# A change to a kernel

A Trainium2 kernel in Tile. Each change is traced through the code before it is run; then its result is given, and at the end why.

## The inputs

From the reference program:

~~~python
D_MODEL = 1024
BATCH = 1
SEQ = 512
DEPTH = 1
GRID_W = 64
CTX_LEN = 256
N_MIXERS = 4
EPS = 1e-6
N_MOD = 6
FNET_GROUPS = 4
FNET_GROUP_DIM = D_MODEL // FNET_GROUPS
NA_HEADS = 16
NA_HEAD_DIM = D_MODEL // NA_HEADS
NA_WIN_ROWS = 8
NA_WIN_COLS = 16
SG_CHUNK = 128
SG_GROUPS = 4
SG_DIM = D_MODEL
SG_GROUP_DIM = SG_DIM // SG_GROUPS
ATT_HEADS = 16
ATT_KV_HEADS = 4
ATT_GROUP = ATT_HEADS // ATT_KV_HEADS
ATT_HEAD_DIM = D_MODEL // ATT_HEADS
ATT_Q_BLOCK = 128
ROPE_THETA = 10000.0
FFN_DIM = 2816
FFN_CONV = 3
MIX_WIDTH = D_MODEL
RWKV_WIDTH = MIX_WIDTH // 2
POOL_WIDTH = MIX_WIDTH - RWKV_WIDTH
HEAD_SIZE = 64
N_HEADS = RWKV_WIDTH // HEAD_SIZE
D_DECAY_LORA = max(32, int(round(1.8 * RWKV_WIDTH ** 0.5 / 32)) * 32)
D_AAA_LORA = max(32, int(round(1.8 * RWKV_WIDTH ** 0.5 / 32)) * 32)
D_GATE_LORA = max(32, int(round(0.6 * RWKV_WIDTH ** 0.8 / 32)) * 32)
POOL_WINDOWS = (2, 4, 8, 16)
N_POOL_GROUPS = len(POOL_WINDOWS)
RWKV_COLS = sum(SPLIT_SIZES[:6])
def setup_inputs(seed=0):
    out = dict(first_inputs(seed))
    for name, value in second_inputs(seed + 1).items():
        if name != "x":
            out[name + "_2"] = value
    return out
def setup_inputs(seed=0):
    import zlib
    import numpy as np
    out = dict(_drawn_inputs(seed))
    spreads = {}
    factors = {'b_mod': 4.217,
     'g_norm_mix': 8.0,
     'g_norm_ffn': 7.515,
     'b_ffn_conv': 38.191,
     'w_lora_up_2': 7.835,
     'a0_2': 4.908,
     'ln_b_2': 8.0,
     'k_k_2': 3.08}
    for name, (base, spread) in spreads.items():
        noise = np.random.default_rng([zlib.crc32(name.encode()), seed]).standard_normal(out[name].shape)
        drawn = base * np.exp(spread * noise) if base else spread * noise
        out[name] = jnp.asarray(drawn.astype(out[name].dtype))
    for name, factor in factors.items():
        out[name] = (out[name] * factor).astype(out[name].dtype)
    return out
~~~

## The kernel

This version passes the check below.

~~~python
import math
import numpy as np
import concourse.bass as bass
import concourse.tile as tile
from concourse import mybir
F32 = mybir.dt.float32
F32R = mybir.dt.float32r
F16 = mybir.dt.float16
AF = mybir.ActivationFunctionType
ALU = mybir.AluOpType
MULT, ADD, SUB = ALU.mult, ALU.add, ALU.subtract
P = 128
S = 512
D = 1024
KD = D // P
FF = 2816
NF = FF // P
THIRDS = ((0, 8), (8, 15), (15, 22))
NPAIR = 4
NCH = S // P
C0 = math.exp(-0.5)
FSCALE = 1.0 / math.sqrt(512.0 * 256.0)
_VEC = [
    ("c", 8), ("b_mod", 48), ("g_mix", 8), ("g_ffn", 8), ("cw0", 22), ("cw1", 22), ("cw2", 22), ("cb", 22),
    ("g_final", 8), ("n1", 8), ("nm", 8), ("n2", 8), ("nf", 8),
    ("mu_g0", 1), ("mu_g1", 1), ("mu_r", 4), ("mu_k", 4), ("mu_v", 4),
    ("w0", 4), ("a0", 4), ("k_k", 4), ("k_a", 4), ("r_k", 4), ("ln_w", 4), ("ln_b", 4), ("pool_scale", 4),
    ("eps", 1), ("gneps", 1), ("sgn", 1),
]
_OFF = {}
_n = 0
for _name, _w in _VEC:
    _OFF[_name] = (_n, _w)
    _n += _w
NV = _n
def _cols(v):
    return np.ascontiguousarray(np.reshape(v, (-1, P)).T)
def _blocks(w):
    k, m = w.shape
    return np.ascontiguousarray(w.reshape(k // P, P, m // P, P).transpose(2, 1, 0, 3)).reshape(m // P, P, k)
def _consts():
    f = np.float32
    l = np.arange(256)[:, None].astype(np.float64)
    kc = np.concatenate([np.arange(0, 257, 2), np.arange(1, 256, 2)])[None, :]
    ks = np.concatenate([np.arange(2, 256, 2), np.arange(1, 256, 2)])[None, :]
    cl = np.cos(2 * np.pi * l * kc / 512) * FSCALE
    sl = np.sin(2 * np.pi * l * ks / 512) * FSCALE
    d = np.arange(256)
    cd = np.cos(2 * np.pi * np.outer(d, d) / 256)
    sd = np.sin(2 * np.pi * np.outer(d, d) / 256)
    lmat = np.concatenate([cl, sl, cd, sd], axis=1).astype(f).reshape(2, P, 1024)
    i = np.arange(P)
    ident = np.eye(P)
    blk = (i[:, None] // 64 == i[None, :] // 64).astype(np.float64)
    strict = (i[:, None] < i[None, :]).astype(np.float64)
    incl = (i[:, None] <= i[None, :]).astype(np.float64)
    cnt = np.zeros((P, 64))
    for gi, win in enumerate((2, 4, 8, 16)):
        cnt[:, gi * 16:(gi + 1) * 16] = 1.0 / np.minimum(np.arange(1, 17), win)
    c32 = np.concatenate([ident, blk, strict, incl, cnt], axis=1).astype(f)
    m = []
    for lev in range(7):
        b = 1 << lev
        t, s = i[:, None], i[None, :]
        m.append(-((t // (2 * b) == s // (2 * b)) & ((t // b) % 2 == 1) & ((s // b) % 2 == 0)).astype(np.float64))
    m[0] = m[0].T
    c16 = np.concatenate(m + [ident], axis=1).astype(np.float16)
    return lmat, c32, c16
_VP = np.concatenate([np.r_[j * P + 64:j * P + P, j * P:j * P + 64] for j in range(NPAIR)])
def _layout(inp):
    a = {k: np.asarray(v) for k, v in inp.items()}
    f = np.float32
    x = a["x"][0]
    out = {}
    out["xT"] = np.ascontiguousarray(x.T).reshape(KD, P, S)
    rev = np.concatenate([[256], np.arange(511, 256, -1)])
    out["xab"] = np.concatenate([x[0:256].reshape(2, P, D), x[rev].reshape(2, P, D)], axis=0)
    mp = np.concatenate([np.r_[o1:o1 + 512, o0:o0 + 512] for o1, o0 in
                         ((1024, 0), (1536, 512), (2048, 2560), (4096, 4608), (3072, 3584), (5120, 5632))])
    out["w_mod"] = np.ascontiguousarray(a["w_mod"][0][:, mp].reshape(KD, P, 6, D).transpose(2, 0, 1, 3))
    def glu(g, u):
        return np.ascontiguousarray(np.stack([_blocks(g), _blocks(u)], axis=1))
    up = a["w_ffn_up"][0]
    out["gu0"] = glu(up[:, :FF], up[:, FF:])
    out["dn0"] = _blocks(a["w_ffn_down"][0])
    out["gu1"] = glu(a["ffn1_w_gate_2"][0], a["ffn1_w_up_2"][0])
    out["dn1"] = _blocks(a["ffn1_w_down_2"][0])
    out["gu2"] = glu(a["ffn2_w_gate_2"][0], a["ffn2_w_up_2"][0])
    out["dn2"] = _blocks(a["ffn2_w_down_2"][0])
    out["fnet"] = _blocks(a["w_fnet_out"][0])
    wo = a["w_out_2"][0]
    out["wout"] = _blocks(np.concatenate([wo[:512][_VP], wo[512:]], axis=0))
    w = a["w_in_2"][0]
    wv = w[:, 1024:1536][:, _VP]
    z64, z32 = np.zeros((D, 64), f), np.zeros((D, 32), f)
    parts = [w[:, 1536:1600], z64, w[:, 1600:1696], z32]
    for j in range(NPAIR):
        for b in (w[:, 512:1024], w[:, 0:512], wv):
            parts.append(b[:, j * P:(j + 1) * P])
    parts.append(w[:, 1696:2208])
    out["win"] = _blocks(np.concatenate(parts, axis=1))
    sm = np.zeros((P, 1536), f)
    sm[0:32, 0:512] = a["w_lora_up_2"][0]
    sm[32:64, 512:1024] = a["a_lora_up_2"][0]
    sm[0:96, 1024:1536] = a["g_lora_up_2"][0][:, _VP]
    out["small"] = sm
    out["wpool"] = np.ascontiguousarray(a["w_pool_2"][0].transpose(1, 0, 2)).reshape(P, 512)
    vec = np.zeros((P, NV), f)
    def put(name, v):
        o, n = _OFF[name]
        vec[:, o:o + n] = _cols(v)
    put("c", a["c"][0])
    put("b_mod", a["b_mod"][0][mp])
    put("g_mix", a["g_norm_mix"][0])
    put("g_ffn", a["g_norm_ffn"][0])
    for t in range(3):
        put("cw%d" % t, a["w_ffn_conv"][0, t])
    put("cb", a["b_ffn_conv"][0])
    put("g_final", a["g_final"])
    put("n1", a["ffn1_norm_2"][0])
    put("nm", a["mix_norm_2"][0])
    put("n2", a["ffn2_norm_2"][0])
    put("nf", a["final_norm_2"])
    mu = a["mu_shift_2"][0]
    z = np.zeros(64, f)
    put("mu_g0", np.concatenate([mu[1536:1600], z]))
    put("mu_g1", np.concatenate([mu[1600:1696], z[:32]]))
    put("mu_r", mu[0:512])
    put("mu_k", mu[512:1024])
    put("mu_v", mu[1024:1536][_VP])
    for n in ("w0", "a0", "k_k", "k_a", "r_k", "pool_scale"):
        put(n, a[n + "_2"][0].reshape(-1))
    for n in ("ln_w", "ln_b"):
        put(n, a[n + "_2"][0][_VP])
    put("eps", np.full(P, 1e-6, f))
    put("gneps", np.full(P, 64e-5, f))
    sg = np.ones(P, f)
    sg[0] = -1.0
    put("sgn", sg)
    out["vec"] = vec
    out["lmat"], out["c32"], out["c16"] = _consts()
    return out
def _build(nc, tc, A, outT, tap=None):
    PSUM = bass.MemoryType.PSUM
    V, SC, G, PE = nc.vector, nc.scalar, nc.gpsimd, nc.tensor
    if tap is None:
        def tap(name, ap):
            pass
    def tt(out, a, b, op, eng=V):
        eng.tensor_tensor(out=out, in0=a, in1=b, op=op)
    def stt(out, a, s, b, op0, op1):
        V.scalar_tensor_tensor(out=out, in0=a, scalar=s, in1=b, op0=op0, op1=op1)
    def act(out, a, func, scale=1.0, bias=0.0):
        SC.activation(out=out, in_=a, func=func, scale=scale, bias=bias)
    def pool(name, bufs=1, space=None):
        cm = tc.tile_pool(name=name, bufs=bufs) if space is None else tc.tile_pool(name=name, bufs=bufs, space=space)
        return cm, cm.__enter__()
    pp_cm, pp = pool("pp")
    wp_cm, wp = pool("wp", 3)
    vec = pp.tile([P, NV], F32, name="vec")
    nc.sync.dma_start(out=vec, in_=A["vec"])
    def vc(name, j=0, n=1):
        o, w = _OFF[name]
        return vec[:, o + j:o + j + n]
    h = [pp.tile([P, S], F32, name=f"h{k}") for k in range(KD)]
    xh = [pp.tile([P, S], F32R, name=f"xh{k}") for k in range(KD)]
    xl = [pp.tile([P, S], F32R, name=f"xl{k}") for k in range(KD)]
    ones = pp.tile([P, P], F32, name="ones")
    V.memset(ones, 1.0)
    R1 = pp.tile([P, S], F32, name="R1")
    st_acc = pp.tile([P, S], F32, name="st_acc")
    st_last = pp.tile([P, S], F32, name="st_last")
    def wsplit(raw, n):
        wh = wp.tile([P, 1024], F32R, tag="wh", name="wh")
        SC.copy(wh[:, :n], raw[:, :n])
        wl = wp.tile([P, 1024], F32R, tag="wl", name="wl")
        tt(wl[:, :n], raw[:, :n], wh[:, :n].bitcast(F32), SUB)
        return wh, wl
    def wload(ap, n):
        raw = wp.tile([P, 1024], F32, tag="raw", name="raw")
        nc.sync.dma_start(out=raw[:, :n], in_=ap)
        return wsplit(raw, n)
    def gemm(ps, w, ks, rh, rl, first, last, k0=0):
        wh, wl = w
        n = len(ks)
        for i, k in enumerate(ks):
            cs = slice((k0 + i) * P, (k0 + i + 1) * P)
            f, l = first and i == 0, last and i == n - 1
            PE.matmul(ps, wh[:, cs], rh[k], start=f, stop=False)
            PE.matmul(ps, wh[:, cs], rl[k], start=False, stop=False)
            PE.matmul(ps, wl[:, cs], rh[k], start=False, stop=l)
    def split(k, src, scale):
        act(xh[k], src, AF.Copy, scale=scale)
        stt(xl[k], src, scale, xh[k].bitcast(F32), MULT, SUB)
    class Stat:
        def __init__(self, pool, name, acc=None, last=None, n=S, bufs=2, tag="st_sq"):
            self.pool, self.name, self.i, self.n, self.bufs, self.tag = pool, name, 0, n, bufs, tag
            self.acc = pool.tile([P, n], F32, name=name + "_acc") if acc is None else acc
            self.last = pool.tile([P, n], F32, name=name + "_last") if last is None else last
        def add(self, src, scale=1.0):
            if self.i == 0:
                act(self.acc, src, AF.Square, scale=scale)
            elif self.i == KD - 1:
                act(self.last, src, AF.Square, scale=scale)
            else:
                sq = self.pool.tile([P, self.n], F32, tag=self.tag, name="sq", bufs=self.bufs)
                act(sq, src, AF.Square, scale=scale)
                tt(self.acc, self.acc, sq, ADD, eng=G)
            self.i += 1
        def sums(self, ps):
            PE.matmul(ps, ones, self.acc, start=True, stop=False)
            PE.matmul(ps, ones, self.last, start=False, stop=True)
            return ps
    def rstd(ps, out, scale=1.0 / D):
        act(out, ps, AF.Sqrt, scale=scale, bias=vc("eps"))
        V.reciprocal(out=out, in_=out)
    cact = pp.tile([P, 8], F32, name="cact")
    act(cact, vc("c", 0, 8), AF.Silu)
    warm = pp.tile([P, 1], F32, name="warm")
    act(warm, vc("eps"), AF.Sqrt)
    def mod_steps(ci, out, on_pool, accp, rawt, tmpt, bank):
        acc = accp.tile([P, D], F32, tag="macc", name=f"macc{ci}", bufs=2 if ci < 5 else 1)
        for k in range(KD):
            raw = rawt()
            nc.sync.dma_start(out=raw, in_=A["w_mod"][ci, k])
            if k == 0:
                act(acc, raw, AF.Copy, scale=cact[:, 0:1])
            elif on_pool:
                t = tmpt()
                act(t, raw, AF.Copy, scale=cact[:, k:k + 1])
                tt(acc, acc, t, ADD, eng=G)
            else:
                stt(acc, raw, cact[:, k:k + 1], acc, MULT, ADD)
            yield
        for hh in range(2):
            pm = bank("pm").rearrange("p (j n) -> p j n", j=4)
            for j in range(4):
                cs = slice((hh * 4 + j) * P, (hh * 4 + j + 1) * P)
                PE.matmul(pm[:, j, 0:96], acc[:, cs], ones[:, 0:96], start=True, stop=True)
            tt(out[:, hh * 4:hh * 4 + 4], pm[:, :, 0], vc("b_mod", ci * 8 + hh * 4, 4), ADD)
        yield
    def run(gen):
        for _ in gen:
            pass
    dp_cm, dp = pool("dp")
    dh = [dp.tile([P, S], F32R, name=f"dh{k}") for k in range(KD)]
    dl_ = [dp.tile([P, S], F32R, name=f"dl{k}") for k in range(KD)]
    modt = [pp.tile([P, 8], F32, name=f"mod{i}") for i in range(6)]
    gt1, sc2, sh2, gt2 = modt[2:]
    gs2 = pp.tile([P, 8], F32, name="gs2")
    ps_cm, psp = pool("ps0", 1, PSUM)
    def mmb(name="mm"):
        return psp.tile([P, S], F32, tag="mm", name=name, bufs=7)
    def auxb(name="aux"):
        return psp.tile([P, S], F32, tag="aux", name=name, bufs=1)
    sp_cm, sp = pool("sp")
    xab = [sp.tile([P, D], F32, name=f"xab{i}") for i in range(4)]
    for i in (0, 2, 1, 3):
        nc.sync.dma_start(out=xab[i], in_=A["xab"][i])
    lm = sp.tile([P, 2, 1024], F32, name="lm")
    for i in range(2):
        nc.sync.dma_start(out=lm[:, i, :], in_=A["lmat"][i])
    ssq = sp.tile([P, 4], F32, name="ssq")
    rs = sp.tile([P, 4], F32, name="rs")
    rsg = sp.tile([P, 1], F32, name="rsg")
    xe = [sp.tile([P, D], F32, name=f"xe{i}") for i in range(2)]
    xeo = sp.tile([P, D], F32, name="xeo")
    xo = [xab[0], xab[1]]
    def tbt():
        return sp.tile([P, D], F32, tag="tb", name="tb", bufs=2)
    for i in range(2):
        for q in (i, 2 + i):
            junk = tbt()
            SC.activation(out=junk, in_=xab[q], func=AF.Square, accum_out=ssq[:, q:q + 1])
        act(rs[:, i:4:2], ssq[:, i:4:2], AF.Sqrt, scale=1.0 / D, bias=vc("eps"))
        V.reciprocal(out=rs[:, i:4:2], in_=rs[:, i:4:2])
        tb = tbt()
        act(tb, xab[2 + i], AF.Copy, scale=rs[:, 2 + i:3 + i])
        stt(xe[i], xab[i], rs[:, i:i + 1], tb, MULT, ADD)
        if i == 0:
            tt(rsg, rs[:, 2:3], vc("sgn"), MULT)
            tb2 = tbt()
            act(tb2, xab[2], AF.Copy, scale=rsg)
            stt(xeo, xab[0], rs[:, 0:1], tb2, MULT, ADD)
        stt(xo[i], xab[i], rs[:, i:i + 1], tb, MULT, SUB)
    gs1 = sp.tile([P, 8], F32, name="gs1")
    def mod_in(ci, on_pool):
        return mod_steps(ci, modt[ci], on_pool, sp,
                         lambda: sp.tile([P, D], F32, tag="mraw", name="mraw", bufs=3), tbt, auxb)
    def mod_half(ci):
        run(mod_in(ci, False))
        stt(gs1[:, 4 * ci:4 * ci + 4], modt[ci][:, 0:4], 1.0, vc("g_mix", 4 * ci, 4), ADD, MULT)
    def ldft(ct):
        cs = slice(ct * P, (ct + 1) * P)
        ps = mmb("zps")
        for (a, b, l0) in ((0, 129, xe[0]), (129, 257, xeo)):
            PE.matmul(ps[:, a:b], l0[:, cs], lm[:, 0, a:b], start=True, stop=False)
            PE.matmul(ps[:, a:b], xe[1][:, cs], lm[:, 1, a:b], start=False, stop=True)
        PE.matmul(ps[:, 257:512], xo[0][:, cs], lm[:, 0, 257:512], start=True, stop=False)
        PE.matmul(ps[:, 257:512], xo[1][:, cs], lm[:, 1, 257:512], start=False, stop=True)
        return ps
    def zevac(ct, ps):
        z = sp.tile([P, S], F32, tag="Z", name="Z", bufs=4)
        act(z, ps, AF.Copy, scale=gs1[:, ct:ct + 1])
        stt(z[:, 0:1], modt[ct // 4][:, 4 + ct % 4:5 + ct % 4], 512.0 * FSCALE, z[:, 0:1], MULT, ADD)
        return z
    def ddft(ct, Z):
        t = ct % 2
        ps = mmb("gps")
        for u in range(2):
            PE.matmul(ps[:, 0:257], lm[:, u, 512 + t * P:512 + (t + 1) * P], Z[u][:, 0:257], start=u == 0, stop=u == 1)
        for u in range(2):
            PE.matmul(ps[:, 257:512], lm[:, u, 768 + t * P:768 + (t + 1) * P], Z[u][:, 257:512],
                      start=u == 0, stop=u == 1)
        gsn = sp.tile([P, 255], F32, tag="gsn", name="gsn", bufs=2)
        SC.copy(gsn, ps[:, 257:512])
        F = sp.tile([P, S], F32, tag="F", name="F", bufs=2)
        tt(F[:, 2:256:2], ps[:, 1:128], gsn[:, 0:127], SUB)
        tt(F[:, 510:256:-2], ps[:, 1:128], gsn[:, 0:127], ADD)
        tt(F[:, 1:256:2], ps[:, 129:257], gsn[:, 127:255], SUB)
        tt(F[:, 511:256:-2], ps[:, 129:257], gsn[:, 127:255], ADD)
        V.tensor_copy(F[:, 0:257:256], ps[:, 0:129:128])
        SC.copy(xh[ct], F)
        tt(xl[ct], F, xh[ct].bitcast(F32), SUB, eng=G)
        tap(f"F{ct}", F)
    for hf in range(2):
        lps = [ldft(4 * hf + c) for c in range(4)]
        mod_half(hf)
        for g in (2 * hf, 2 * hf + 1):
            Z = [zevac(2 * g + t, lps[2 * (g % 2) + t]) for t in range(2)]
            for t in range(2):
                ddft(2 * g + t, Z)
    def later():
        yield from mod_in(2, True)
        yield from mod_in(3, False)
        stt(gs2, sc2, 1.0, vc("g_ffn", 0, 8), ADD, MULT)
        yield from mod_in(4, True)
    lat = later()
    def adv(n):
        for _ in range(n):
            next(lat, None)
    for k in range(4):
        nc.sync.dma_start(out=h[k], in_=A["xT"][k])
    adv(5)
    st = Stat(sp, "s1", st_acc, st_last)
    for m in range(KD):
        w = wload(A["fnet"][m], 1024)
        if m < 4:
            nc.sync.dma_start(out=h[m + 4], in_=A["xT"][m + 4])
        ps = mmb("fps")
        gemm(ps, w, range(KD), xh, xl, True, True)
        adv(4)
        stt(h[m], ps, gt1[:, m:m + 1], h[m], MULT, ADD)
        st.add(h[m])
    adv(99)
    for m in range(KD):
        act(dh[m], h[m], AF.Copy, scale=gs2[:, m:m + 1])
        stt(dl_[m], h[m], gs2[:, m:m + 1], dh[m].bitcast(F32), MULT, SUB)
    sp_cm.__exit__(None, None, None)
    fp_cm, fp = pool("f0")
    Ra = fp.tile([P, S], F32, name="Ra")
    Rb = fp.tile([P, S], F32, name="Rb")
    def zmake():
        rstd(st.sums(auxb("s1")), Ra)
        for k in range(KD):
            zz = fp.tile([P, S], F32, tag="cv", name="zz", bufs=2)
            tt(zz, h[k], Ra, MULT)
            z2 = fp.tile([P, S], F32, tag="sl", name="z2", bufs=2)
            act(z2, zz, AF.Identity, scale=gs2[:, k:k + 1], bias=sh2[:, k:k + 1])
            SC.copy(xh[k], z2)
            tt(xl[k], z2, xh[k].bitcast(F32), SUB)
            tap(f"z{k}", z2)
    def ffn(fp, mmb, gu, dn, hidden, down_scale, post, late, first=None, halves=False):
        ring = {}
        def put(f, hm):
            hh = fp.tile([P, S], F32R, tag="hmh", name="hmh", bufs=11)
            SC.copy(hh, hm)
            hl = fp.tile([P, S], F32R, tag="hml", name="hml", bufs=11)
            tt(hl, hm, hh.bitcast(F32), SUB)
            ring[f] = (hh, hl)
        def emit_up(f):
            ws = [wload(A[gu][f, i], 1024) for i in range(2)]
            pss = [mmb(f"up{i}") for i in range(2)]
            if f == 0:
                for k in range(KD):
                    for i in range(2):
                        gemm(pss[i], ws[i], [k], xh, xl, k == 0, k == KD - 1, k0=k)
                late()
            else:
                for i in range(2):
                    gemm(pss[i], ws[i], range(KD), xh, xl, True, True)
            put(f, hidden(f, pss[0], pss[1]))
        nxt = 0 if first is None else first(put)
        for ti, (a, b) in enumerate(THIRDS):
            for f in range(nxt, min(b + 1, NF)):
                emit_up(f)
            nxt = min(b + 1, NF)
            lastt = ti == len(THIRDS) - 1
            for hv in range(2 if lastt and halves else 1):
                tok = slice(256 * hv, 256 * hv + 256) if lastt and halves else slice(0, S)
                rh = {f: ring[f][0][:, tok] for f in range(a, b)}
                rl = {f: ring[f][1][:, tok] for f in range(a, b)}
                for m in range(KD):
                    w = wload(A[dn][m, :, a * P:b * P], (b - a) * P)
                    ps = mmb("dps")[:, 0:tok.stop - tok.start]
                    gemm(ps, w, range(a, b), rh, rl, True, True)
                    stt(h[m][:, tok], ps, down_scale(m), h[m][:, tok], MULT, ADD)
                    if lastt:
                        post(m, tok)
    def conv_hidden(f, pg, pu):
        t = fp.tile([P, S], F32, tag="cv", name="cv", bufs=2)
        act(t, pg, AF.Identity, scale=vc("cw1", f), bias=vc("cb", f))
        stt(t[:, 1:S], pg[:, 0:S - 1], vc("cw0", f), t[:, 1:S], MULT, ADD)
        stt(t[:, 0:S - 1], pg[:, 1:S], vc("cw2", f), t[:, 0:S - 1], MULT, ADD)
        s = fp.tile([P, S], F32, tag="sl", name="sl", bufs=2)
        act(s, t, AF.Silu)
        hm = fp.tile([P, S], F32, tag="hm", name="hm", bufs=2)
        tt(hm, s, pu, MULT)
        next(mod5, None)
        return hm
    mod5 = mod_steps(5, gt2, False, fp, lambda: wp.tile([P, D], F32, tag="raw", name="mraw"), None, auxb)
    def first0(put):
        s2 = fp.tile([P, KD, 2], F32R, name="s2hl")
        SC.copy(s2[:, :, 0], sh2)
        tt(s2[:, :, 1], sh2, s2[:, :, 0].bitcast(F32), SUB)
        bsb = fp.tile([P, 4], F32, name="bsb")
        pss = {}
        bps = mmb("bps")
        for f in range(2):
            for i in range(2):
                w = wload(A["gu0"][f, i], 1024)
                j = 2 * f + i
                ps = pss[j] = mmb(f"fu{i}")
                gemm(ps, w, range(KD), dh, dl_, True, True)
                if j == 0:
                    zmake()
                for k in range(KD):
                    cs = slice(k * P, (k + 1) * P)
                    PE.matmul(bps[:, 4 * j:4 * j + 2], w[0][:, cs], s2[:, k, :], start=k == 0, stop=False)
                    PE.matmul(bps[:, 4 * j:4 * j + 2], w[1][:, cs], s2[:, k, :], start=False, stop=k == KD - 1)
        bv = bps[:, 0:16].rearrange("p (j n) -> p j n", n=4)
        b0 = fp.tile([P, 4], F32, name="b0")
        SC.copy(b0, bv[:, :, 0])
        tt(bsb, bv[:, :, 1], b0, ADD)
        for f in range(2):
            vv = []
            for i in range(2):
                t = fp.tile([P, S], F32, tag="uu", name="du", bufs=2)
                tt(t, pss[2 * f + i], Ra, MULT)
                act(t, t, AF.Identity, bias=bsb[:, 2 * f + i:2 * f + i + 1])
                vv.append(t)
            put(f, conv_hidden(f, vv[0], vv[1]))
        return 2
    gfn = fp.tile([P, 8], F32, name="gfn")
    tt(gfn, vc("g_final", 0, 8), vc("n1", 0, 8), MULT)
    sa, sb = Stat(fp, "s2a", st_acc, st_last), Stat(fp, "s2b")
    def post0(m, tok):
        split(m, h[m], gfn[:, m:m + 1])
        sa.add(h[m])
        sb.add(h[m], scale=vc("g_final", m))
    ffn(fp, mmb, "gu0", "dn0", conv_hidden, lambda m: gt2[:, m:m + 1], post0, None, first=first0)
    def late1():
        rstd(sa.sums(auxb("s2a")), Ra)
        tt(R1, Ra, Ra, MULT)
        tt(Rb, sb.sums(auxb("s2b")), R1, MULT)
        rstd(Rb, Rb)
        tt(R1, Ra, Rb, MULT)
        for k in range(KD):
            stt(h[k], h[k], vc("g_final", k), Ra, MULT, MULT)
            tap(f"x2_{k}", h[k])
    def glu_hidden(fp):
        def hidden(f, pg, pu):
            t = fp.tile([P, S], F32, tag="cv", name="cv", bufs=2)
            tt(t, pg, R1, MULT)
            s = fp.tile([P, S], F32, tag="sl", name="sl", bufs=2)
            act(s, t, AF.Silu)
            u = fp.tile([P, S], F32, tag="uu", name="uu", bufs=2)
            tt(u, pu, R1, MULT)
            hm = fp.tile([P, S], F32, tag="hm", name="hm", bufs=2)
            tt(hm, s, u, MULT, eng=G)
            return hm
        return hidden
    s3 = Stat(fp, "s3", st_acc, st_last)
    def post1(m, tok):
        split(m, h[m], vc("nm", m))
        s3.add(h[m])
        tap(f"x3_{m}", h[m])
    ffn(fp, mmb, "gu1", "dn1", glu_hidden(fp), lambda m: 0.5, post1, late1)
    fp_cm.__exit__(None, None, None)
    ps_cm.__exit__(None, None, None)
    dp_cm.__exit__(None, None, None)
    dr_cm = tc.tile_pool(name="dr", bufs=1, space=bass.MemoryType.DRAM)
    dr = dr_cm.__enter__()
    hres = [dr.tile([P, S], F32, name=f"hres{k}") for k in range(KD)]
    for k in range(KD):
        nc.gpsimd.dma_start(out=hres[k], in_=h[k])
    with tc.tile_pool(name="rk", bufs=1) as rk, tc.tile_pool(name="ps3", bufs=1, space=PSUM) as psp:
        c32 = rk.tile([P, 576], F32, name="c32")
        nc.gpsimd.dma_start(out=c32, in_=A["c32"])
        c16 = rk.tile([P, 1024], F16, name="c16")
        nc.gpsimd.dma_start(out=c16, in_=A["c16"])
        sm = rk.tile([P, 1536], F32, name="sm")
        nc.gpsimd.dma_start(out=sm, in_=A["small"])
        ident, blk = c32[:, 0:128], c32[:, 128:256]
        mask = c32[:, 256:512].unsqueeze(1).to_broadcast([P, 2, 256])
        cnt = c32[:, 512:576]
        id16 = c16[:, 896:1024]
        om = rk.tile([P, 14], F32, name="om")
        o = _OFF["mu_g0"][0]
        V.tensor_scalar(out=om, in0=vec[:, o:o + 14], scalar1=-1.0, scalar2=1.0, op0=MULT, op1=ADD)
        nrk = rk.tile([P, 4], F32, name="nrk")
        V.tensor_scalar(out=nrk, in0=vc("r_k", 0, 4), scalar1=-1.0, scalar2=None, op0=MULT)
        omka = rk.tile([P, 4], F32, name="omka")
        V.tensor_scalar(out=omka, in0=vc("k_a", 0, 4), scalar1=-1.0, scalar2=1.0, op0=MULT, op1=ADD)
        Sb = [None] + [rk.tile([P, P], F32, name=f"S{i}") for i in (1, 2, 3)]
        for t in Sb[1:]:
            G.memset(t, 0.0)
        phis = [rk.tile([P, 2, P], F32, name="phi")]
        for t in phis:
            G.memset(t, 0.0)
        def T(tag, n=S, dt=F32, bufs=1):
            return rk.tile([P, n], dt, tag=tag, name=tag, bufs=bufs)
        def T4(tag, dt=F32, bufs=1):
            return rk.tile([P, NCH, P], dt, tag=tag, name=tag, bufs=bufs)
        def bank(tag):
            return psp.tile([P, S], F32, tag=tag, name=tag, bufs={"pj": 2, "mm": 4, "qq": 2}[tag])
        def ch(t):
            return t.rearrange("p (c n) -> p c n", c=NCH)
        def bc(m):
            return m.unsqueeze(1).to_broadcast([P, NCH, P])
        def mm4(ps, lhs, rhs):
            for c in range(NCH):
                PE.matmul(ps[:, c * P:(c + 1) * P], lhs(c), rhs(c), start=True, stop=True)
        def proj(mt):
            w = wload(A["win"][mt], 1024)
            ps = bank("pj")
            for k in range(KD):
                gemm(ps, w, [k], xh, xl, k == 0, k == KD - 1, k0=k)
                if k % 2:
                    yield
            return ps
        def shifted(mt, mi, tag, bufs=1):
            ps = yield from proj(mt)
            if mt == 0:
                rstd(s3.sums(bank("qq")), R2)
            pr = T("praw", 528)
            G.memset(pr[:, 0:1], 0.0)
            tt(pr[:, 1:513], ps, R2, MULT)
            t = T("psh")
            act(t, pr[:, 0:512], AF.Copy, scale=vec[:, o + mi:o + mi + 1])
            out = T(tag, bufs=bufs)
            stt(out, pr[:, 1:513], om[:, mi:mi + 1], t, MULT, ADD)
            yield
            return out
        def lora(base, rhs, j, tag):
            ps = bank(tag)
            PE.matmul(ps, sm[:, base + j * P:base + (j + 1) * P], rhs, start=True, stop=True)
            return ps
        R2 = rk.tile([P, S], F32, name="R2")
        L = {}
        prep, mid = {}, {}
        ys = [None] * 8
        def p_stage(j):
            if j == 0:
                L["g0"] = yield from shifted(0, 0, "g0")
                L["th"] = T("th")
                act(L["th"], L["g0"], AF.Tanh)
                L["sgm"] = yield from shifted(1, 1, "sgm")
                act(L["sgm"], L["sgm"], AF.Sigmoid)
            ps = lora(0, L["th"], j, "qq")
            sg = T("sg")
            act(sg, ps, AF.Sigmoid, bias=vc("w0", j))
            ps = lora(512, L["g0"], j, "qq")
            a = T("a")
            act(a, ps, AF.Sigmoid, bias=vc("a0", j))
            yield
            cum = T("cum")
            for c in range(NCH):
                cs = slice(c * P, (c + 1) * P)
                V.tensor_tensor_scan(out=cum[:, cs], data0=ones, data1=sg[:, cs], initial=0.0, op0=MULT, op1=ADD)
            dl = T("dl", 528)[:, 0:516].rearrange("p (c n) -> p c n", c=NCH)
            cumc = ch(cum)
            tt(dl[:, :, 1:129], cumc, cumc[:, :, 63:64].to_broadcast([P, NCH, P]), SUB)
            V.tensor_scalar(out=dl[:, :, 0:1], in0=cumc[:, :, 63:64], scalar1=-1.0, scalar2=None, op0=MULT)
            gm = rk.tile([P, 4], F32, tag="gm", name="gm", bufs=2)
            tt(gm[:, 0:3], dl[:, 0:3, 128], cumc[:, 1:4, 63], ADD)
            act(gm[:, 0:3], gm[:, 0:3], AF.Exp, scale=-C0)
            em = rk.tile([P, NCH, P], F32, tag="sg", name="em")
            act(em, dl[:, :, 1:129], AF.Exp, scale=C0)
            ep = dl
            act(ep, dl, AF.Exp, scale=-C0)
            yield
            k = yield from shifted(2 + 3 * j, 6 + j, "k")
            kk = T("kk")
            act(kk, k, AF.Copy, scale=vc("k_k", j))
            kq = T("cum")
            act(kq, k, AF.Square, scale=vc("k_k", j))
            ps = bank("qq")
            PE.matmul(ps, blk, kq, start=True, stop=True)
            V.tensor_scalar(out=kq, in0=ps, scalar1=1e-24, scalar2=None, op0=ALU.max)
            act(kq, kq, AF.Sqrt)
            V.reciprocal(out=kq, in_=kq)
            tt(kk, kk, kq, MULT)
            be = T("be")
            tt(be, kk, a, MULT, eng=G)
            tt(ch(be), ch(be), em, MULT, eng=G)
            kf = T("kf", bufs=2)
            act(kf, a, AF.Identity, scale=vc("k_a", j), bias=omka[:, j:j + 1])
            tt(kf, kf, k, MULT)
            ka = T("ka")
            tt(ch(ka), ch(kf), em, MULT, eng=G)
            al = kk
            tt(ch(al), ch(kk), ep[:, :, 0:128], MULT)
            yield
            r = yield from shifted(3 + 3 * j, 2 + j, "a")
            rho = T("rho", bufs=2)
            tt(ch(rho), ch(r), ep[:, :, 1:129], MULT)
            rkf = kf
            tt(rkf, r, kf, MULT, eng=G)
            yield
            v = yield from shifted(4 + 3 * j, 10 + j, "v", bufs=2)
            prep[j] = dict(al=al, be=be, ka=ka, rho=rho, rkf=rkf, v=v, gm=gm)
        def m_stage(j):
            d = prep[j]
            al, be, ka, rho, v, gm = d["al"], d["be"], d["ka"], d["rho"], d["v"], d["gm"]
            AR = rk.tile([P, NCH, 2, 2, P], F32, tag="AR", name="AR")
            for hh in range(2):
                q, z = slice(64 * hh, 64 * hh + 64), slice(64 - 64 * hh, 128 - 64 * hh)
                G.memset(AR[z, :, hh], 0.0)
                SC.copy(AR[q, :, hh, 0, :], ch(al)[q])
                SC.copy(AR[q, :, hh, 1, :], ch(rho)[q])
            AQ = rk.tile([P, NCH, 2, 2, P], F32, tag="AQ", name="AQ")
            BQ = rk.tile([P, NCH, 2, 2, P], F32, tag="BQ", name="BQ")
            at16 = [T4(f"at{hh}", F16) for hh in range(2)]
            for src, dst in ((be, AQ), (ka, BQ)):
                for c in range(NCH):
                    ps = bank("mm")
                    PE.matmul(ps, src[:, c * P:(c + 1) * P], AR[:, c].rearrange("p a b n -> p (a b n)"),
                              start=True, stop=True)
                    tt(dst[:, c].rearrange("p a b n -> p a (b n)"), ps.rearrange("p (a n) -> p a n", a=2), mask, MULT)
                    yield
            TT, Tm = [None, None], [None, None]
            for hh in range(2):
                G.tensor_scalar(out=at16[hh], in0=AQ[:, :, hh, 0, :], scalar1=1.0, scalar2=0.0, op0=MULT, op1=ADD)
                TT[hh] = T4(f"TT{hh}", F16)
                tt(TT[hh], at16[hh], bc(c16[:, 0:128]), MULT)
                tt(TT[hh], TT[hh], bc(id16), ADD)
                tt(AQ[:, :, hh, 0, :], AQ[:, :, hh, 0, :], bc(ident), ADD, eng=G)
            for hh in range(2):
                ps = bank("mm")
                mm4(ps, lambda c: TT[hh][:, c, :], lambda c: id16)
                Tm[hh] = T4(f"Tm{hh}", F16)
                SC.copy(Tm[hh], ch(ps))
            yield
            rh = [T4(f"rh{hh}") for hh in range(2)]
            vt, bt, kt = T("vt"), T("bt"), T("kt")
            def tokm(src, dst):
                ps = bank("mm")
                for c in range(NCH):
                    PE.transpose(ps[:, c * P:(c + 1) * P], src[:, c * P:(c + 1) * P], ident)
                if dst is not None:
                    SC.copy(dst, ps)
                else:
                    for hh in range(2):
                        q = slice(64 * hh, 64 * hh + 64)
                        SC.copy(rh[hh][:, :, q], ch(ps)[:, :, q])
            def gmat(hh):
                ps = bank("mm")
                mm4(ps, lambda c: BQ[:, c, hh, 0, :], lambda c: vt[:, c * P:(c + 1) * P])
                q = slice(64 - 64 * hh, 128 - 64 * hh)
                SC.mul(rh[hh][:, :, q], ch(ps)[:, :, q], -1.0)
            extra = [lambda: tokm(al, None), lambda: tokm(v, vt), lambda: tokm(be, bt), lambda: tokm(ka, kt),
                     lambda: gmat(0), lambda: gmat(1)]
            TT32 = [None, None]
            for lev in range(1, 7):
                b = 1 << lev
                xn, y1, y2 = [None, None], [None, None], [None, None]
                for hh in range(2):
                    e = lambda t: t.rearrange("p c (n two b) -> p c n two b", two=2, b=b)
                    y0 = bank("mm")
                    for c in range(NCH):
                        PE.matmul(y0[:, c * 64:(c + 1) * 64], at16[hh][:, c, :], e(Tm[hh])[:, c, :, 0, :],
                                  start=True, stop=True)
                    xn[hh] = T4(f"xn{hh}", F16, bufs=2)
                    G.memset(e(xn[hh])[:, :, :, 1, :], 0.0)
                    mk = c16[:, lev * P:(lev + 1) * P].rearrange("p (n two b) -> p n two b", two=2, b=b)[:, :, 0, :]
                    tt(e(xn[hh])[:, :, :, 0, :], y0[:, 0:256].rearrange("p (c n b) -> p c n b", c=NCH, b=b),
                       mk.unsqueeze(1).to_broadcast([P, NCH, 64 // b, b]), MULT)
                    yield
                for hh in range(2):
                    e = lambda t: t.rearrange("p c (n two b) -> p c n two b", two=2, b=b)
                    if lev < 6:
                        ps = bank("mm")
                        for c in range(NCH):
                            PE.matmul(ps[:, c * 64:(c + 1) * 64], TT[hh][:, c, :], e(xn[hh])[:, c, :, 0, :],
                                      start=True, stop=True)
                        ps2 = bank("mm")
                        for c in range(NCH):
                            PE.matmul(ps2[:, c * 64:(c + 1) * 64], xn[hh][:, c, :], e(TT[hh])[:, c, :, 1, :],
                                      start=True, stop=True)
                        pv = lambda t: t[:, 0:256].rearrange("p (c n b) -> p c n b", c=NCH, b=b)
                        tt(e(Tm[hh])[:, :, :, 0, :], e(Tm[hh])[:, :, :, 0, :], pv(ps), ADD)
                        tt(e(TT[hh])[:, :, :, 1, :], e(TT[hh])[:, :, :, 1, :], pv(ps2), ADD)
                    else:
                        ps2 = bank("mm")
                        mm4(ps2, lambda c: xn[hh][:, c, :], lambda c: TT[hh][:, c, :])
                        TT32[hh] = T4(f"TT32{hh}")
                        tt(TT32[hh], TT[hh], ch(ps2), ADD)
                    yield
                extra[lev - 1]()
                yield
            X = [None, None]
            for hh in range(2):
                ps = bank("mm")
                mm4(ps, lambda c: TT32[hh][:, c, :], lambda c: rh[hh][:, c, :])
                X[hh] = T4(f"X{hh}")
                SC.copy(X[hh], ch(ps))
                yield
            for it in range(1):
                rr = [None, None]
                for hh in range(2):
                    ps = bank("mm")
                    mm4(ps, lambda c: AQ[:, c, hh, 0, :], lambda c: X[hh][:, c, :])
                    rr[hh] = T4(f"rr{hh}")
                    tt(rr[hh], rh[hh], ch(ps), SUB)
                    yield
                for hh in range(2):
                    ps = bank("mm")
                    mm4(ps, lambda c: TT32[hh][:, c, :], lambda c: rr[hh][:, c, :])
                    tt(X[hh], X[hh], ch(ps), ADD)
                    yield
            y0 = T("y0")
            rt = rk.tile([P, 3, P], F32, tag="rt", name="rt")
            for hh in range(2):
                q, z = slice(64 * hh, 64 * hh + 64), slice(64 - 64 * hh, 128 - 64 * hh)
                ps = bank("mm")
                for c in range(NCH):
                    cs = slice(c * P, (c + 1) * P)
                    PE.matmul(ps[:, cs], X[hh][:, c, :], AQ[:, c, hh, 1, :], start=True, stop=False,
                              skip_group_check=True)
                    PE.matmul(ps[z, cs], vt[:, c * P + 64 - 64 * hh:c * P + 128 - 64 * hh], BQ[:, c, hh, 1, :],
                              start=False, stop=True, skip_group_check=True)
                tt(rt[q], ch(rho)[q, 1:4], ch(ps)[q, 1:4], SUB)
                SC.copy(y0[z], ps[z])
                yield
            phi = phis[0]
            ps = bank("mm")
            psq = bank("mm")
            for c in (1, 2):
                for hh in range(2):
                    q = slice(64 * hh, 64 * hh + 64)
                    PE.matmul(ps[q, (c - 1) * 64:c * 64], X[hh][:, c, q], bt[:, c * P + 64 * hh:c * P + 64 * hh + 64],
                              start=True, stop=True)
            for c in range(3):
                for hh in range(2):
                    q = slice(64 * hh, 64 * hh + 64)
                    z = slice(64 - 64 * hh, 128 - 64 * hh)
                    kc = slice(c * P + 64 * hh, c * P + 64 * hh + 64)
                    PE.matmul(psq[q, c * 64:(c + 1) * 64], kt[:, kc], vt[:, c * P + 64 - 64 * hh:c * P + 128 - 64 * hh],
                              start=True, stop=False)
                    PE.matmul(psq[q, c * 64:(c + 1) * 64], bt[:, kc], X[hh][:, c, z], start=False, stop=True)
            for hh in range(2):
                q = slice(64 * hh, 64 * hh + 64)
                tt(phi[q, :, q], ident[q, q].unsqueeze(1).to_broadcast([64, 2, 64]),
                   ps[q, 0:128].rearrange("p (c n) -> p c n", c=2), SUB)
            psi = rk.tile([P, 3, 64], F32, tag="psi", name="psi")
            for c in range(3):
                act(psi[:, c, :], psq[:, c * 64:(c + 1) * 64], AF.Copy, scale=gm[:, c:c + 1])
            yield
            mid[j] = dict(y0=y0, rt=rt, phi=phi, psi=psi)
        def q_stage(j):
            d, e = prep[j], mid[j]
            rt, phi, psi, gm = e["rt"], e["phi"], e["psi"], d["gm"]
            yps = bank("qq")
            for c in range(3):
                ps = None
                if c > 0:
                    ps = bank("qq")
                    PE.matmul(ps[:, 0:P], phi[:, c - 1, :], Sb[c], start=True, stop=True)
                for hh in range(2):
                    q, z = slice(64 * hh, 64 * hh + 64), slice(64 - 64 * hh, 128 - 64 * hh)
                    if c == 0:
                        V.tensor_copy(Sb[1][q, z], psi[q, 0, :])
                    else:
                        stt(Sb[c + 1][q, z], ps[q, z], gm[q, c:c + 1], psi[q, c, :], MULT, ADD)
                PE.matmul(yps[:, c * P:(c + 1) * P], Sb[c + 1], rt[:, c, :], start=True, stop=True)
                yield
            y = e["y0"]
            tt(y[:, P:S], y[:, P:S], yps[:, 0:384], ADD)
            tap(f"yr{j}", y)
            ps = bank("qq")
            PE.matmul(ps, blk, y, start=True, stop=True)
            stt(y, ps, -1.0 / 64.0, y, MULT, ADD)
            yield
            yq = T("yq")
            act(yq, y, AF.Square)
            ps = bank("qq")
            PE.matmul(ps, blk, yq, start=True, stop=True)
            act(yq, ps, AF.Sqrt, scale=1.0 / 64.0, bias=vc("gneps"))
            V.reciprocal(out=yq, in_=yq)
            yield
            tt(y, y, yq, MULT)
            act(y, y, AF.Identity, scale=vc("ln_w", j), bias=vc("ln_b", j))
            brk = rk.tile([P, P], F32, tag="brk", name="brk")
            act(brk, blk, AF.Identity, scale=nrk[:, j:j + 1], bias=vc("r_k", j))
            ps = bank("qq")
            PE.matmul(ps, brk, d["rkf"], start=True, stop=True)
            bv = T("yq")
            tt(bv, ps, d["v"], MULT)
            tt(y, y, bv, ADD, eng=G)
            yield
            ps = lora(1024, L["sgm"], j, "qq")
            yf = h[4 + j] if j < 3 else T("kk")
            tt(yf, y, ps, MULT)
            tap(f"yf{j}", yf)
            ys[j] = yf
            yield
        def pool_stage():
            wpl = wp.tile([P, 1024], F32, tag="raw", name="wpl")
            nc.sync.dma_start(out=wpl[:, 0:512], in_=A["wpool"])
            wpk = T("be")
            SC.copy(wpk, wpl[:, 0:512])
            for gi, win in enumerate((2, 4, 8, 16)):
                ps = yield from proj(14 + gi)
                cur = T("praw", 528)
                G.memset(cur[:, 0:16], 0.0)
                tt(cur[:, 16:528], ps, R2, MULT)
                pl = T("psh")
                G.tensor_scalar(out=pl, in0=cur[:, 16:528], scalar1=-1.0, scalar2=0.0, op0=MULT, op1=ADD)
                w = 1
                while w < win:
                    nx = T("dl" if w in (1, 4) else "praw", 528)
                    G.memset(nx[:, 0:16], 0.0)
                    tt(nx[:, 16:528], cur[:, 16:528], cur[:, 16 - w:528 - w], ADD, eng=G)
                    cur = nx
                    w *= 2
                stt(pl[:, 16:512], cur[:, 32:528], 1.0 / win, pl[:, 16:512], MULT, ADD)
                tt(cur[:, 16:32], cur[:, 16:32], cnt[:, gi * 16:gi * 16 + 16], MULT)
                tt(pl[:, 0:16], cur[:, 16:32], pl[:, 0:16], ADD)
                yield
                ps = bank("qq")
                PE.matmul(ps, wpk[:, gi * P:(gi + 1) * P], pl, start=True, stop=True)
                yf = h[gi]
                act(yf, ps, AF.Copy, scale=vc("pool_scale", gi))
                tap(f"yf{4 + gi}", yf)
                ys[4 + gi] = yf
                yield
            for k in (4, 5, 6, 7):
                ysplit(k)
                yield
        def ysplit(k):
            src = ys[k]
            if k >= 4:
                yh[k], yl[k] = xh[k - 4], xl[k - 4]
            else:
                yh[k] = T(("be", "ka", "k", "praw")[k], (S, S, S, 528)[k], dt=F32R)[:, 0:S]
                yl[k] = T(("sg", "cum", "a", "psh")[k], dt=F32R)
            SC.copy(yh[k], src)
            tt(yl[k], src, yh[k].bitcast(F32), SUB)
            m = k - 4 if k >= 4 else k + 4
            nc.gpsimd.dma_start(out=h[m], in_=hres[m])
        yh, yl = {}, {}
        def wcat(parts):
            raw = wp.tile([P, 1024], F32, tag="raw", name="wraw")
            n = 0
            for ap, shape in parts:
                w = int(np.prod(shape))
                nc.sync.dma_start(out=raw[:, n:n + w].rearrange("p (m n) -> p m n", m=shape[0]), in_=ap)
                n += w
            return wsplit(raw, n)
        s4 = Stat(rk, "s4", st_acc, st_last, tag="rho")
        W = A["wout"]
        acc = {}
        def wout_stage():
            for m in range(6):
                w = wload(W[m], 1024)
                acc[m] = bank("mm" if m < 4 else "pj")
                for i, k in enumerate((4, 5, 6, 7, 0, 1, 2)):
                    gemm(acc[m], w, [k], yh, yl, i == 0, False, k0=k)
                    yield
        def wout_tail():
            w = wcat([(W[6:8, :, 512:1024].rearrange("m p n -> p m n"), (2, 512))])
            w3 = wcat([(W[0:6, :, 384:512].rearrange("m p n -> p m n"), (6, 128))])
            w67 = wcat([(W[6:8, :, 0:512].rearrange("m p n -> p m n"), (2, 512))])
            for m in (6, 7):
                acc[m] = bank("qq")
                gemm(acc[m], w, [4, 5, 6, 7], yh, yl, True, False, k0=4 * (m - 6))
            for m in range(KD):
                if m < 6:
                    gemm(acc[m], w3, [3], yh, yl, False, True, k0=m)
                else:
                    gemm(acc[m], w67, [0, 1, 2, 3], yh, yl, False, True, k0=4 * (m - 6))
                tt(h[m], h[m], acc[m], ADD)
                split(m, h[m], vc("n2", m))
                s4.add(h[m])
                tap(f"x4_{m}", h[m])
        def drive(main, *fill):
            fill = [[g, r, 0.0] for g, r in fill]
            for _ in main:
                for f in fill:
                    f[2] += f[1]
                    while f[2] >= 1.0 and f[0] is not None:
                        f[2] -= 1.0
                        if next(f[0], "end") == "end":
                            f[0] = None
            for f in fill:
                if f[0] is not None:
                    for _ in f[0]:
                        pass
        drive(p_stage(0))
        for j in range(NPAIR):
            fills = [(p_stage(j + 1) if j < 3 else pool_stage(), 0.6)]
            if j > 0:
                fills.insert(0, (q_stage(j - 1), 0.4))
            drive(m_stage(j), *fills)
        for k in (0, 1, 2):
            ysplit(k)
        drive(wout_stage(), (q_stage(3), 0.5))
        ysplit(3)
        wout_tail()
    dr_cm.__exit__(None, None, None)
    fp_cm, fp = pool("f2")
    ps_cm, psp = pool("ps4", 8, PSUM)
    def mm2(name="mm"):
        return psp.tile([P, S], F32, tag="mm", name=name)
    def late2():
        rstd(s4.sums(mm2("s4")), R1)
    s5 = [Stat(fp, f"s5{i}", n=256) for i in range(2)]
    hn = [None] * KD
    R5 = [fp.tile([P, 256], F32, name=f"R5{i}") for i in range(2)]
    def post2(m, tok):
        hv = tok.start // 256
        if m == 0 and hv == 0:
            act(warm, warm, AF.Sqrt)
        s5[hv].add(h[m][:, tok])
        if m % 2:
            hn[m] = fp.tile([P, 256], F32, tag="hn", name="hn", bufs=4)
            act(hn[m], h[m][:, tok], AF.Copy, scale=vc("nf", m))
        if m == KD - 1:
            rstd(s5[hv].sums(mm2("s5")[:, 0:256]), R5[hv])
            for k in range(KD):
                ot = fp.tile([P, 256], F32, tag="ot", name="ot", bufs=8)
                if k % 2:
                    tt(ot, hn[k], R5[hv], MULT, eng=G)
                else:
                    stt(ot, h[k][:, tok], vc("nf", k), R5[hv], MULT, MULT)
                eng = nc.sync if k % 2 == 0 else nc.scalar
                eng.dma_start(out=outT[k][:, tok], in_=ot)
    ffn(fp, mm2, "gu2", "dn2", glu_hidden(fp), lambda m: 0.5, post2, late2, halves=True)
    ps_cm.__exit__(None, None, None)
    fp_cm.__exit__(None, None, None)
    wp_cm.__exit__(None, None, None)
    pp_cm.__exit__(None, None, None)
def kernel(**inputs):
    import concourse.bacc as bacc
    from concourse.bass_utils import run_bass_kernel_spmd
    arrays = _layout(inputs)
    nc = bacc.Bacc("TRN2", target_bir_lowering=False, num_devices=1)
    A = {k: nc.dram_tensor("in_" + k, v.shape, mybir.dt.from_np(v.dtype), kind="ExternalInput").ap()
         for k, v in arrays.items()}
    outT = nc.dram_tensor("out_0", (KD, P, S), F32, kind="ExternalOutput").ap()
    with tile.TileContext(nc) as tc:
        _build(nc, tc, A, outT)
    r = run_bass_kernel_spmd(nc, [{"in_" + k: v for k, v in arrays.items()}], core_ids=[0])
    got = r.results[0]["out_0"]
    return np.ascontiguousarray(np.reshape(got, (D, S)).T)[None]
~~~

## The check

Each version is built for the chip and then run in the instruction-level simulator with its race detector on. The run must end, and the outputs must be finite and agree with the reference within bounds. A version can fail by a data race, a semaphore race, a deadlock, NaN or inf, wrong values, a read of memory that it has not written, or a refusal by the build. The simulator fills memory that was never written with NaN and refuses most reads of bytes that still belong to an earlier tile. Tile gives a tile its slot at its first write; tiles of one tag take their slots in the order in which the code first writes them, while other ready work may be reordered; a deadlock over slots is found when the kernel is built.

## Change 1, to the kernel above

~~~diff
--- before.py
+++ after.py
@@ -222,7 +222,7 @@
         acc = accp.tile([P, D], F32, tag="macc", name=f"macc{ci}", bufs=2 if ci < 5 else 1)
         for k in range(KD):
             raw = rawt()
-            nc.sync.dma_start(out=raw, in_=A["w_mod"][ci, k])
+            (nc.gpsimd if 2 <= ci < 5 else nc.sync).dma_start(out=raw, in_=A["w_mod"][ci, k])
             if k == 0:
                 act(acc, raw, AF.Copy, scale=cact[:, 0:1])
             elif on_pool:
@@ -286,7 +286,8 @@
     gs1 = sp.tile([P, 8], F32, name="gs1")
     def mod_in(ci, on_pool):
         return mod_steps(ci, modt[ci], on_pool, sp,
-                         lambda: sp.tile([P, D], F32, tag="mraw", name="mraw", bufs=3), tbt, auxb)
+                         lambda: sp.tile([P, D], F32, tag="mrawp" if on_pool else "mraw", name="mraw",
+                                         bufs=2), tbt, auxb)
     def mod_half(ci):
         run(mod_in(ci, False))
         stt(gs1[:, 4 * ci:4 * ci + 4], modt[ci][:, 0:4], 1.0, vc("g_mix", 4 * ci, 4), ADD, MULT)
@@ -314,14 +315,14 @@
                       start=u == 0, stop=u == 1)
         gsn = sp.tile([P, 255], F32, tag="gsn", name="gsn", bufs=2)
         SC.copy(gsn, ps[:, 257:512])
-        F = sp.tile([P, S], F32, tag="F", name="F", bufs=2)
+        F = sp.tile([P, S], F32, tag="F", name="F", bufs=1)
         tt(F[:, 2:256:2], ps[:, 1:128], gsn[:, 0:127], SUB)
         tt(F[:, 510:256:-2], ps[:, 1:128], gsn[:, 0:127], ADD)
         tt(F[:, 1:256:2], ps[:, 129:257], gsn[:, 127:255], SUB)
         tt(F[:, 511:256:-2], ps[:, 129:257], gsn[:, 127:255], ADD)
         V.tensor_copy(F[:, 0:257:256], ps[:, 0:129:128])
         SC.copy(xh[ct], F)
-        tt(xl[ct], F, xh[ct].bitcast(F32), SUB, eng=G)
+        tt(xl[ct], F, xh[ct].bitcast(F32), SUB)
         tap(f"F{ct}", F)
     for hf in range(2):
         lps = [ldft(4 * hf + c) for c in range(4)]
@@ -330,29 +331,39 @@
             Z = [zevac(2 * g + t, lps[2 * (g % 2) + t]) for t in range(2)]
             for t in range(2):
                 ddft(2 * g + t, Z)
-    def later():
+    def later_pool():
         yield from mod_in(2, True)
+        yield from mod_in(4, True)
+    def later_dve():
         yield from mod_in(3, False)
         stt(gs2, sc2, 1.0, vc("g_ffn", 0, 8), ADD, MULT)
-        yield from mod_in(4, True)
-    lat = later()
-    def adv(n):
-        for _ in range(n):
-            next(lat, None)
+        yield
+    lat = [later_pool(), later_dve()]
+    def adv(*n):
+        for g, c in zip(lat, n):
+            for _ in range(c):
+                next(g, None)
     for k in range(4):
         nc.sync.dma_start(out=h[k], in_=A["xT"][k])
-    adv(5)
-    st = Stat(sp, "s1", st_acc, st_last)
+    adv(3, 0)
+    st = Stat(sp, "s1", st_acc, st_last, bufs=1)
+    fps = []
+    def fevac(m):
+        stt(h[m], fps[m], gt1[:, m:m + 1], h[m], MULT, ADD)
+        st.add(h[m])
     for m in range(KD):
         w = wload(A["fnet"][m], 1024)
         if m < 4:
             nc.sync.dma_start(out=h[m + 4], in_=A["xT"][m + 4])
         ps = mmb("fps")
         gemm(ps, w, range(KD), xh, xl, True, True)
-        adv(4)
-        stt(h[m], ps, gt1[:, m:m + 1], h[m], MULT, ADD)
-        st.add(h[m])
-    adv(99)
+        adv(3, 2)
+        fps.append(ps)
+        if m >= 2:
+            fevac(m - 2)
+    fevac(6)
+    fevac(7)
+    adv(99, 99)
     for m in range(KD):
         act(dh[m], h[m], AF.Copy, scale=gs2[:, m:m + 1])
         stt(dl_[m], h[m], gs2[:, m:m + 1], dh[m].bitcast(F32), MULT, SUB)
~~~

### Trace

1. The diff in order.
 - `mod_steps`: the `w_mod` load moves to the gpsimd queue for ci 2, 3, 4.
 - `mod_in`: raw tiles split into tags `mrawp` (on_pool) and `mraw`, 2 slots each, where one tag had 3.
 - `ddft`: `F` goes from 2 slots to 1; the `xl[ct]` subtraction moves from GpSimd to VectorE.
 - `later` is split into `later_pool` (ci 2, 4) and `later_dve` (ci 3, `gs2`); `adv` takes two counts.
 - The fnet loop: `Stat` `st_sq` goes from 2 slots to 1; evacuation of `h[m]` is delayed by two trips through `fps`/`fevac`, tag `mm` (7 banks).

2. Space in `sp`. `mraw`/`mrawp`: 3 x 4096 = 12288 B becomes 4 x 4096 = 16384 B, so +4096. `F` loses 2048 B. `st_sq` is [P, 512] F32 and loses 2048 B. Net change is 0 B, so the pool that fitted still fits. No other tile is added.

3. Is the load legal on gpsimd? `raw` is F32 [128, 1024] in SBUF, `A["w_mod"][ci, k]` is F32 [128, 1024] in DRAM: same dtype, no transpose, dim 0 is the partitions. The Trainium skill's DMA page ties only cast and accumulate to that path and transpose to the other; a plain copy is legal there. Each row is a 4 KiB run, 128 rows per load, 24 loads. Closed. ci 0, 1 and 5 remain on sync, so `mod5` is unaffected.

4. Is `gt1` written before `fevac` reads it? `mod_steps` yields once per k (8 times), and the ninth `next` runs both halves of `tt(out[:, hh * 4:hh * 4 + 4], ...)`. `adv(3, 0)` runs k=0..2. Trip m=0 with `adv(3, 2)` brings pool steps to 6; m=1 brings them to 9, so `modt[2]` is written in full at m=1. The first `fevac(0)` is at m=2, after that trip's `adv`. The read follows the write in the code, so a dependency is recorded. Closed.

5. Are `sc2`, `gs2` and `sh2` finished? The dve generator advances 2 per trip: 2, 4, 6, 8, 10 at m=4. Step 9 writes `modt[3]`, step 10 runs the `gs2` stt. The pool generator needs 18 steps for ci 2 and 4; after m=5 it has 3 + 18 = 21. `adv(99, 99)` exhausts both. `dh[m]` reads `gs2` after that, and `first0` and `zmake` read `sh2` later still. The unpacking `gt1, sc2, sh2, gt2 = modt[2:]` matches indices 2, 3, 4, 5. Closed.

6. Can two interleaved generators starve `macc` with 2 slots? First writes go macc0, macc1, macc2 (before the loop), macc3 (m=0), macc4 (pool step 10, at m=2). macc2's last reader is the matmul in pool step 9 at m=1, before macc4's first write in the code. At that point macc3 holds one slot and macc2's slot is releasable. No cycle. macc0 and macc1 ended in `mod_half`.

7. Raw slots. `mrawp` k needs the reader of an earlier `mrawp` tile, an `act` on ScalarE, which is earlier in code. That `act` writes a `tb` slot, whose previous user two earlier was read by a GpSimd add, earlier again. So a gpsimd DMA waiting on `mrawp` depends only on GpSimd adds issued before it. For `mraw` in ci 3 the reader is `stt(acc, raw, ...)` on VectorE, or `act` for k=0, each earlier in code. Does that VectorE queue wait on a later gpsimd load? `fevac(m - 2)` on VectorE needs fnet gemm m-2 and `gt1`; `gt1` needs only ci 2 loads and adds, all emitted by m=1. All edges point back in code order, so no ring forms. Closed.

8. PSUM. `fps` tiles hold tag `mm`: at trip m, tiles m, m-1, m-2 are live, three of 7 banks, since `fevac(m - 2)` runs in that trip. After the loop, 6 and 7 drain. The Python list keeps references, but release depends on accessors, and each tile has its gemm and one stt. Each gemm ends with `stop=l` true at its last k, before the read. `aux` has one bank: each `pm` is written by four matmuls and read by one `tt` within the same step, so two generators never hold it half-used.

9. One-slot tags. `F`: five VectorE writes, `SC.copy(xh[ct], F)`, then the VectorE subtraction; the next `F` is first written after both readers in code, so a wait, not a cycle. All of F's 512 columns are written: evens 2..254, odds 1..255, mirrors 510..258 and 511..257, and 0 and 256. `st_sq`: `act(sq, ...)` then the GpSimd add, consecutive in `add`, so the slot frees before the next. Closed.

10. Moved `xl` write: `tt(xl[ct], F, xh[ct].bitcast(F32), SUB)` has both inputs in SBUF from partition 0 and an F32R output, legal on VectorE. `xh[ct]` is written by the copy on the line before; fnet gemm reads `xl` afterwards. Cross-engine order comes from Tile's recorded accesses. The formula is unchanged.

11. Statistics order. `st.add` is called for m=0..5 within the loop, then 6 and 7. Index 0 writes `st_acc`, index 7 writes `st_last`, 1..6 accumulate. `h[m]` was loaded before the loop for m<4, and `h[m + 4]` at trips 0..3, before `fevac(4)` at m=6. `zmake` takes the sums after. The values match the earlier version.

12. GpSimd neighbours. The chain `acc += t` has consecutive Pool instructions on the same partitions, so each core rereads its own share; no cross-core dependency. The Pool DMA writes `raw`, which only ScalarE and VectorE read, after completion waits.

13. Weighing. No new read precedes its write and no slot wait runs forward. The riskiest access is the delayed `fevac(0)` reading `gt1`; `adv(3, 2)` at m=1, reaching step 9, closes it. The forecast is a pass, with the residue lying in how the gpsimd queue's loads are scheduled against slots.

Verdict before the run: it passes the check (chance of passing: 90 in 100).

### Result

The version passed the check.

## Why change 1 passed

A near version read memory that it had not written, or went out of bounds:

~~~text
RuntimeError: Attempt to read data for sbuf tensor mod2_117 (id: 55) accessed memory that's uninitialized
~~~

From that version to this one:

~~~diff
--- before.py
+++ after.py
@@ -348,4 +348,8 @@
     adv(3, 0)
     st = Stat(sp, "s1", st_acc, st_last, bufs=1)
+    fps = []
+    def fevac(m):
+        stt(h[m], fps[m], gt1[:, m:m + 1], h[m], MULT, ADD)
+        st.add(h[m])
     for m in range(KD):
         w = wload(A["fnet"][m], 1024)
@@ -355,6 +359,9 @@
         gemm(ps, w, range(KD), xh, xl, True, True)
         adv(3, 2)
-        stt(h[m], ps, gt1[:, m:m + 1], h[m], MULT, ADD)
-        st.add(h[m])
+        fps.append(ps)
+        if m >= 2:
+            fevac(m - 2)
+    fevac(6)
+    fevac(7)
     adv(99, 99)
     for m in range(KD):
~~~

The riskiest read is the one of `gt1`, which is `modt[2]`. Its write is emitted inside the fnet loop, one trip later than before the change. `mod_steps` writes its `out` only on the ninth `next`, after eight `yield`s. `adv(3, 0)` takes three steps; `adv(3, 2)` raises the pool generator's count to 6 at m=0 and 9 at m=1, so both `tt(out[:, hh * 4:hh * 4 + 4], ...)` are emitted at m=1.

The line that keeps it right is `if m >= 2: fevac(m - 2)`. The first read of `gt1` is emitted at m=2, after the write, so Tile records the dependency.

The near version ran `stt(h[m], ps, gt1[:, m:m + 1], h[m], MULT, ADD)` at m=0, after six steps, with no earlier write to depend on. Its message names `mod2_117` as uninitialized, which matches `name=f"mod{i}"` for i=2. The deciding rule comes from the code and the message: a read emitted before its write has no producer to wait for.

The delay costs three live `fps` banks of seven. The one-slot `F` and `st_sq`, and two-slot `macc`, have their last readers emitted before the first write that reuses the slot.

The trace in hindsight. The forecast was right. Step 4 decided it: 3, 6, then 9 steps at m=1, with the first `fevac` at m=2. Step 7 has false words: "depends only on GpSimd adds issued before it". For k=0 the `act` writes `acc`, not a `tb` slot; for ci 4 that is `macc4`, whose slot waits on matmuls reading `macc2`. For ci 2 the first two `tb` tiles follow setup tiles: a `junk` that nothing reads and a `tb` that VectorE reads. The words that `gt1` "needs only ci 2 loads and adds" also leave out the ScalarE `act`s and the matmuls on `acc`, emitted by m=1 as well. All of these precede their waiters in the code, so the absence of a ring stands. The pass settles, for the simulator, the doubt about gpsimd loads against slots left in step 13; the chip was not run.

To carry over. When work is spread over generator steps interleaved with a loop, count the `next` calls up to the step that writes each result, and check that the first read is emitted after that call.
